# A change to a kernel

A Trainium2 kernel in Tile for eight cores. Each change is traced through the code before it is run; then its result is given, and at the end why.

## The inputs

From the reference program:

~~~python
D_MODEL = 1024
BATCH = 1
SEQ = 512
DEPTH = 1
DEC_BATCH = 1
DEC_SEQ = 1024
PAST_LEN = 128
CONV_W = D_MODEL // 2
POOL_W = D_MODEL // 2
N_POOL_GROUPS = 4
POOL_GC = POOL_W // N_POOL_GROUPS
POOL_WINDOWS = (2, 4, 8, 16)
KERNEL_SIZE = 31
IN_COLS = 2 * CONV_W + POOL_W
N_EXPERTS = 16
CAPACITY_FACTOR = 2
D_EXPERT = 2 * D_MODEL
PLE_DIM = 256
EPS = 1e-6
kernel_name = "hybrid_conv_pool_ec_encoder"
_drawn_inputs = setup_float32
def setup_float32(seed: int = 0) -> dict:
    key = jax.random.key(0)
    ks = jax.random.split(key, 24)
    f = jnp.float32
    nrm = lambda k, shape, scale: jax.random.normal(k, shape, f) * scale
    return {
        "x_prompt": nrm(ks[0], (BATCH, SEQ, D_MODEL), 1.0),
        "x_sample": nrm(ks[1], (DEC_BATCH, DEC_SEQ, D_MODEL), 1.0),
        "p_prompt": nrm(ks[2], (DEPTH, BATCH, SEQ, PLE_DIM), 1.0),
        "p_sample": nrm(ks[3], (DEPTH, DEC_BATCH, DEC_SEQ, PLE_DIM), 1.0),
        "norm1_g": 1.0 + nrm(ks[4], (DEPTH, D_MODEL), 0.02),
        "w_in": nrm(ks[5], (DEPTH, D_MODEL, IN_COLS), D_MODEL ** -0.5),
        "conv_k": nrm(ks[6], (DEPTH, KERNEL_SIZE, 1, CONV_W), KERNEL_SIZE ** -0.5),
        "conv_b": nrm(ks[7], (DEPTH, CONV_W), 0.02),
        "conv_ln_g": 1.0 + nrm(ks[8], (DEPTH, CONV_W), 0.02),
        "conv_ln_b": nrm(ks[9], (DEPTH, CONV_W), 0.02),
        "pool_w": nrm(ks[10], (DEPTH, N_POOL_GROUPS, POOL_GC, POOL_GC), POOL_GC ** -0.5),
        "pool_scale": 1.0 + nrm(ks[11], (DEPTH, N_POOL_GROUPS, POOL_GC), 0.1),
        "w_out": nrm(ks[12], (DEPTH, D_MODEL, D_MODEL), D_MODEL ** -0.5),
        "norm2_g": 1.0 + nrm(ks[13], (DEPTH, D_MODEL), 0.02),
        "w_router": nrm(ks[14], (DEPTH, D_MODEL, N_EXPERTS), D_MODEL ** -0.5),
        "w_gate": nrm(ks[15], (DEPTH, N_EXPERTS, D_MODEL, D_EXPERT), D_MODEL ** -0.5),
        "w_up": nrm(ks[16], (DEPTH, N_EXPERTS, D_MODEL, D_EXPERT), D_MODEL ** -0.5),
        "w_down": nrm(ks[17], (DEPTH, N_EXPERTS, D_EXPERT, D_MODEL), D_EXPERT ** -0.5),
        "w_ple": nrm(ks[18], (DEPTH, PLE_DIM, D_MODEL), PLE_DIM ** -0.5),
        "w_pg": nrm(ks[19], (DEPTH, D_MODEL, D_MODEL), D_MODEL ** -0.5),
        "b_pg": nrm(ks[20], (DEPTH, D_MODEL), 0.02),
        "final_g": 1.0 + nrm(ks[21], (D_MODEL,), 0.02),
    }
def setup_float32(seed=0):
    import zlib
    import numpy as np
    out = dict(_drawn_inputs(seed))
    spreads = {}
    factors = {'norm1_g': 3.583,
     'conv_b': 3.83,
     'conv_ln_g': 5.438,
     'conv_ln_b': 6.709,
     'norm2_g': 4.704,
     'b_pg': 200.0,
     'final_g': 20.769}
    for name, (base, spread) in spreads.items():
        noise = np.random.default_rng([zlib.crc32(name.encode()), seed]).standard_normal(out[name].shape)
        drawn = base * np.exp(spread * noise) if base else spread * noise
        out[name] = __import__('jax').numpy.asarray(drawn.astype(out[name].dtype))
    for name, factor in factors.items():
        out[name] = (out[name] * factor).astype(out[name].dtype)
    return out
def setup_inputs():
    return {k: jnp.asarray(v).astype(jnp.bfloat16) for k, v in setup_float32(0).items()}
~~~

## The kernel

This version passes the check below. Parts that the changes do not touch are left out, as marked.

~~~python
import numpy as np
import concourse.bass as bass
import concourse.tile as tile
from concourse import mybir
from concourse.libnrt import PhysicalAddress
from concourse.replica_groups import get_dma_mask_from_physical, logical_to_physical_core_id
F32, BF16, F16 = mybir.dt.float32, mybir.dt.bfloat16, mybir.dt.float16
ACT = mybir.ActivationFunctionType
ALU = mybir.AluOpType
AX = mybir.AxisListType
GROUP = [list(range(8))]
EPS = 1e-6
RING = 13
def input_shard_spec():
    c8 = ("core_a", "core_b", "hbm")
    return {
        "p_prompt": (None, None, c8, None),
        "p_sample": (None, None, c8, None),
        "w_gate": (None, c8, None, None),
        "w_up": (None, c8, None, None),
        "w_down": (None, c8, None, None),
    }
# ... lines 23 to 46 left out
def run(g):
    for _ in g:
        pass
def adv(g, n):
    for _ in range(n):
        next(g, None)
def mix(main, side, every, first=0):
    n = -first
    for _ in main:
        n += 1
        if n >= every:
            n = 0
            next(side, None)
        yield
    run(side)
class Seq:
    def __init__(self, name, n):
        self.s, self.n, self.nx, self.L, self.cap = name, n, n + 32, 8 * n, n
        self.nt = self.L // 128
def kernel(tc, ins, outs):
# ... lines 67 to 72 left out
    P, S = Seq("P", 64), Seq("S", 128)
    P.npe, S.npe = 2, 2
    from contextlib import ExitStack
    es = ExitStack()
    cp = es.enter_context(tc.sbuf_pool(name="cp", bufs=1))
    wp = es.enter_context(tc.sbuf_pool(name="wp", bufs=RING))
    lp = es.enter_context(tc.sbuf_pool(name="lp", bufs=1))
    psm = es.enter_context(tc.psum_pool(name="psm", bufs=4))
    pst = es.enter_context(tc.psum_pool(name="pst", bufs=2))
    pss = es.enter_context(tc.psum_pool(name="pss", bufs=2))
    dp = es.enter_context(tc.tile_pool(name="dp", bufs=1, space=bass.MemoryType.DRAM))
    fs = ExitStack()
    fp = fs.enter_context(tc.sbuf_pool(name="fp", bufs=1))
    def mm_tile(shape, dtype=F32, name="mm"):
        return psm.tile(shape, dtype, name=name, tag="mm")
    def tr_tile(shape, dtype=F32, name="tr"):
        return pst.tile(shape, dtype, name=name, tag="tr")
    def sm_tile(shape, dtype=F32, name="sm"):
        return pss.tile(shape, dtype, name=name, tag="sm")
    def wtile(dtype=BF16):
        return wp.tile([128, 8192 // mybir.dt.size(dtype)], dtype, name="w", tag="w")
    epst = cp.tile([128, 1], F32, name="epst")
    nc.vector.memset(epst[:], EPS)
    warm = cp.tile([128, 1], F32, name="warm")
# ... lines 97 to 100 left out
    xB = fp.tile([128, 1024], BF16, name="xB")
    xA = fp.tile([128, 1024], BF16, name="xA")
# ... lines 103 to 110 left out
    kck = fp.tile([31, 512], BF16, name="kck", tag="kck")
    nc.gpsimd.dma_start(out=kck[:], in_=ins["conv_k"][0, :, 0, :])
    g1b = fp.tile([128, 1024], BF16, name="g1b", tag="g1b")
    mask = cp.tile([128, 1], F32, name="mask")
    ct = cp.tile([128, 792], F32, name="ct")
    nc.sync.dma_start(out=mask[:], in_=mask_d[bass.ds(pid, 1), :, :].rearrange("a p f -> (a p) f"))
    nc.sync.dma_start(out=g1b[:], in_=ins["norm1_g"][0:1, :].to_broadcast([128, 1024]))
    nc.sync.dma_start(out=ct[:, 0:128], in_=ct_d[:, 0:128])
    hTu = wtile(F16)
    def load_w(src, pat_k):
        t = wtile()
        v = t[:].rearrange("p (k f) -> p k f", k=pat_k)
        nc.sync.dma_start(out=v, in_=src.rearrange("(k p) f -> p k f", p=128))
        return v
# ... lines 125 to 132 left out
    vin = fp.tile([24, 128], BF16, name="vin")
# ... lines 134 to 138 left out
    icnt = fp.tile([128, 4, 192], F32, name="icnt")
    nc.sync.dma_start(out=icnt[:].rearrange("p a b -> p (a b)"), in_=icnt_d[bass.ds(pid, 1), :].to_broadcast([128, 768]))
    poolw = fp.tile([128, 4, 128], BF16, name="poolw")
    nc.sync.dma_start(out=poolw[:], in_=ins["pool_w"][0].rearrange("g c d -> c g d"))
    wr = fp.tile([128, 8, 16], BF16, name="wr")
    nc.sync.dma_start(out=wr[:], in_=ins["w_router"][0].rearrange("(k p) e -> p k e", p=128))
    ones = cp.tile([128, 1], BF16, name="ones")
    ve.memset(ones[:], 1.0)
    mones = cp.tile([128, 1], BF16, name="mones")
    ve.memset(mones[:], -1.0)
    onerow = cp.tile([1, 128], BF16, name="onerow")
    ve.memset(onerow[:], 1.0)
    mhalf = cp.tile([128, 1], F32, name="mhalf")
    ve.memset(mhalf[:], -0.5)
    idf = ct[:, 0:128]
    idb = cp.tile([128, 128], BF16, name="idb")
    idh = cp.tile([128, 128], F16, name="idh")
    gem = ct[:, 256:384]
    def rstd_of(src, scale, eps, n, name):
        t = lp.tile([128, 1], F32, name=name + "t")
        ve.tensor_scalar(out=t[0:n], in0=src, scalar1=scale, scalar2=eps, op0=ALU.mult, op1=ALU.add)
        r = lp.tile([128, 1], F32, name=name + "r")
        gp.tensor_tensor(out=r[0:n], in0=t[0:n], in1=mhalf[0:n], op=ALU.pow)
        return r
# ... lines 163 to 165 left out
    def norm1_stat(tn, x):
        ss = lp.tile([128, 1], F32, name="ss" + tn)
        junk = fp.tile([128, 1024], BF16, name="junk", tag="t2k" if tn == "A" else "h2kb")
        sc.activation(out=junk[:], in_=x[:], func=ACT.Square, accum_out=ss[:])
        sq = lp.tile([128, 1], F32, name="sq" + tn)
        sc.activation(out=sq[:], in_=ss[:], func=ACT.Sqrt, scale=1.0 / 1024, bias=epst[:])
        return sq
    def norm1_rstd(tn, sq):
        r = lp.tile([128, 1], F32, name="r1" + tn)
        ve.reciprocal(out=r[:], in_=sq[:])
        if tn == "B":
            rm = lp.tile([128, 1], F32, name="rm")
            ve.tensor_tensor(out=rm[:], in0=r[:], in1=mask[:], op=ALU.mult)
            r = rm
        return r
    def norm1(tn, x, r):
        h = fp.tile([128, 1024], F32, name="h", tag="f4k")
        hh = fp.tile([128, 1024], F16, name="hh", tag="h2ka")
        hl = fp.tile([128, 1024], F16, name="hl", tag="h2kb")
# ... lines 185 to 190 left out
        for i, src in enumerate((hh, hl)):
            yield
            for k0 in (0, 4):
                tp = tr_tile([128, 4, 128], F16)
                for k in range(4):
                    pe.transpose(tp[:, k, :], src[:, (k0 + k) * 128:(k0 + k + 1) * 128], idh[:])
# ... lines 197 to 203 left out
    EN = mybir.EngineType
    es.enter_context(tc.manual_schedule(engines={EN.PE, EN.DVE, EN.Activation, EN.Pool}))
    ve.tensor_copy(out=idb[:], in_=idf)
    ve.tensor_copy(out=idh[:], in_=idf)
    kps = sm_tile([128, 4, 32], BF16)
    for j in range(4):
        pe.transpose(kps[:, j, 0:31], kck[:, j * 128:(j + 1) * 128], idb[0:31, 0:31])
    kT = fp.tile([128, 4, 31], F32, name="kT")
    ve.tensor_scalar(out=kT[:], in0=kps[:, :, 0:31], scalar1=0.5, scalar2=None, op0=ALU.mult)
    sB = norm1_stat("B", xB)
    nB = norm1("B", xB, norm1_rstd("B", sB))
    sA = norm1_stat("A", xA)
    adv(nB, 3)
    nA = norm1("A", xA, norm1_rstd("A", sA))
    adv(nA, 1)
    diag = []
    for j in range(3):
        d = wtile()[:, 0:3968].rearrange("p (k c) -> p k c", k=31)
        gp.affine_select(out=d, in_=kT[:, j, :].unsqueeze(2).to_broadcast([128, 31, 128]), pattern=[[0, 31], [1, 128]],
                         compare_op=ALU.is_equal, fill=0.0, base=0, channel_multiplier=-1)
        diag.append(d)
    w_out = [load_w(ins["w_out"][0, :, j * 512:(j + 1) * 512], 8) for j in range(2)]
    def in_matmul(out, q, unit, j, c=slice(None), parts=(0, 1)):
        for i in parts:
            for k in range(8):
                pe.matmul(out, lhsT=w_in[unit][:, k, j * 128:(j + 1) * 128], rhs=q.hT[i][:, k, c], start=i == 0 and k == 0, stop=i == 1 and k == 7)
    def zpool(q):
        q.zp = fp.tile([128, 4, q.nx], F32, name="zp" + q.s)
        for gs in ((3, 2), (1, 0)) if q is P else ((3,), (2,), (1,), (0,)):
            ps = {}
            for i in range(2):
                for g in gs:
                    c = slice(16 - (1 << g), 15 + q.n + (1 << g))
                    if i == 0:
                        ps[g] = mm_tile([128, q.n + (2 << g) - 1], name="zpp")
                    in_matmul(ps[g][:], q, 2, g, c, (i,))
                if q is P and i == 0:
                    yield
            for g in gs:
                c = slice(16 - (1 << g), 15 + q.n + (1 << g))
                sc.copy(out=q.zp[:, g, c], in_=ps[g][:])
            yield
    def zconv(q):
        n, nx, s = q.n, q.nx, q.s
        nh = q.npe
        q.uh = fp.tile([128, nh, nx], F16, name="uh" + s)
        q.ul = fp.tile([128, nh, nx], F16, name="ul" + s)
        q.u3 = fp.tile([128, 4 - nh, nx], F32, name="u3" + s)
        for j in [*range(nh, 4), *range(nh)]:
            zz = mm_tile([128, 2, nx], name="zz")
            in_matmul(zz[:, 0, :], q, 0, j)
            in_matmul(zz[:, 1, :], q, 1, j)
            th = fp.tile([128, 160], F32, name="th", tag="th", bufs=2)
            sc.activation(out=th[:, 0:nx], in_=zz[:, 1, :], func=ACT.Tanh, scale=0.5)
            if j >= nh:
                u2 = q.u3[:, j - nh, :]
            else:
                u2 = fp.tile([128, 160], F32, name="u2", tag="u2", bufs=2)[:, 0:nx]
            ve.scalar_tensor_tensor(out=u2, in0=th[:, 0:nx], scalar=1.0, in1=zz[:, 0, :], op0=ALU.add, op1=ALU.mult)
            if j < nh:
                sc.copy(out=q.uh[:, j, :], in_=u2)
                yield
                ve.tensor_tensor(out=q.ul[:, j, :], in0=u2, in1=q.uh[:, j, :], op=ALU.subtract)
            yield
    def conv(q):
        n, s = q.n, q.s
        m = 0
        for j in range(q.npe):
            cps = mm_tile([128, n], name="cps")
            for i, src in enumerate((q.uh, q.ul)):
                for k in range(31):
                    pe.matmul(cps[:], lhsT=diag[j][:, k, :], rhs=src[:, j, 1 + k:1 + k + n], start=(i == 0 and k == 0), stop=(i == 1 and k == 30))
                    m += 1
                    if m % 6 == 0 and not (i and k == 30):
                        yield
            sc.activation(out=q.c[:, j, :], in_=cps[:], func=ACT.Identity, bias=cb[:, j:j + 1])
            yield
    def taps_pool(q, j):
        n = q.n
        c, c2 = q.c[:, j, :], fp.tile([128, n], F32, name="c2%s%d" % (q.s, j))[:]
        for k in range(31):
            u, acc = q.u3[:, j - q.npe, 1 + k:1 + k + n], (c, c2)[k % 2]
            if k == 0:
                sc.activation(out=c, in_=u, func=ACT.Identity, scale=kT[:, j, 0:1], bias=cb[:, j:j + 1])
            elif k == 1:
                sc.activation(out=c2, in_=u, func=ACT.Identity, scale=kT[:, j, 1:2])
            else:
                p = fp.tile([128, n], F32, name="tapp", tag="tapp", bufs=4)
                sc.activation(out=p[:], in_=u, func=ACT.Identity, scale=kT[:, j, k:k + 1])
                gp.tensor_tensor(out=acc, in0=acc, in1=p[:], op=ALU.add)
            yield
        gp.tensor_tensor(out=c, in0=c, in1=c2, op=ALU.add)
    def taps(q):
        n = q.n
        if q is P:
            q.c = fp.tile([128, 4, n], F32, name="c" + q.s)
        if q is S:
            c2 = fp.tile([128, n], F32, name="c2" + q.s)
        for k in range(31):
            for j in range(q.npe if q is P else 3, 4):
                c, u = q.c[:, j, :], q.u3[:, j - q.npe, 1 + k:1 + k + n]
                if q is S and k % 2:
                    c = c2[:]
                if k == 0:
                    ve.tensor_scalar(out=c, in0=u, scalar1=kT[:, j, 0:1], scalar2=cb[:, j:j + 1], op0=ALU.mult, op1=ALU.add)
                elif k == 1 and q is S:
                    ve.tensor_scalar(out=c, in0=u, scalar1=kT[:, j, 1:2], scalar2=None, op0=ALU.mult)
                else:
                    ve.scalar_tensor_tensor(out=c, in0=u, scalar=kT[:, j, k:k + 1], in1=c, op0=ALU.mult, op1=ALU.add)
                yield
        if q is S:
            yield
            ve.tensor_tensor(out=q.c[:, 3, :], in0=q.c[:, 3, :], in1=c2[:], op=ALU.add)
    def pool_branch(q, gs=(3, 2, 1, 0)):
        n, nx, s = q.n, q.nx, q.s
        base = 0 if q is P else 64
        if gs[0] == 3:
            q.phl_ = {}
            q.yh = fp.tile([128, 8, n], F16, name="yh" + s, tag="h2ka" if q is S else "yhP")
            q.yl = fp.tile([128, 8, n], F16, name="yl" + s, tag="h2kb" if q is S else "ylP")
        for g in gs:
            a = q.zp[:, g, :]
            cur, lo, hi = a, 16 - (1 << g), 15 + n + (1 << g)
            for st in range(g + 1):
                left = 1 if st == 0 else 1 << (st - 1)
                right = 0 if st == 0 else 1 << (st - 1)
                nxt_t = fp.tile([128, 160], F32, name="pw", tag="pw", bufs=3)
                gp.tensor_tensor(out=nxt_t[:, lo + left:hi - right], in0=cur[:, lo:hi - right - left], in1=cur[:, lo + left + right:hi], op=ALU.add)
                cur, lo, hi = nxt_t, lo + left, hi - right
            m1 = fp.tile([128, 128], F32, name="pm1", tag="pm1", bufs=4)
            gp.tensor_tensor(out=m1[:, 0:n], in0=cur[:, 16:16 + n], in1=icnt[:, g, base:base + n], op=ALU.mult)
            gp.tensor_tensor(out=m1[:, 0:n], in0=m1[:, 0:n], in1=a[:, 16:16 + n], op=ALU.subtract)
            ph = fp.tile([128, 128], F16, name="ph", tag="ph", bufs=8)
            gp.tensor_copy(out=ph[:, 0:n], in_=m1[:, 0:n])
            pl = fp.tile([128, 128], F16, name="pl", tag="pl", bufs=8)
            gp.tensor_tensor(out=pl[:, 0:n], in0=m1[:, 0:n], in1=ph[:, 0:n], op=ALU.subtract)
            q.phl_[g] = (ph, pl)
    def pool_mm(q):
        n = q.n
        yps = mm_tile([128, 4, n], name="yps")
        for g in (3, 2, 1, 0):
            ph, pl = q.phl_[g]
            pe.matmul(yps[:, g, :], lhsT=poolw[:, g, :], rhs=ph[:, 0:n], start=True, stop=False)
            pe.matmul(yps[:, g, :], lhsT=poolw[:, g, :], rhs=pl[:, 0:n], start=False, stop=True)
        y = fp.tile([128, 4, n], F32, name="y", tag="nt")
        ve.tensor_tensor(out=y[:], in0=yps[:], in1=psc.unsqueeze(2).to_broadcast([128, 4, n]), op=ALU.mult)
        sc.copy(out=q.yh[:, 4:8, :], in_=y[:])
        yield
        ve.tensor_tensor(out=q.yl[:, 4:8, :], in0=y[:], in1=q.yh[:, 4:8, :], op=ALU.subtract)
    def layer_norm(q):
        n, s = q.n, q.s
        lnp = sm_tile([n, 512], F32, name="lnp" + s)
        for j in (0, 2, 3, 1):
            pe.transpose(lnp[:, j * 128:(j + 1) * 128], q.c[:, j, :], idf)
        bst = lp.tile([128, 6], F32, name="bst" + s)
        yield
        ve.bn_stats(out=bst[0:n], in_=lnp[:])
        bag = lp.tile([128, 2], F32, name="bag" + s)
        ve.bn_aggr(out=bag[0:n], in_=bst[0:n])
        r = rstd_of(bag[0:n, 1:2], 1.0, EPS, n, "ln" + s)
        yield
        cn = fp.tile([128, 512], F32, name="cn", tag="g1b")
        ve.tensor_scalar(out=cn[0:n], in0=lnp[:], scalar1=bag[0:n, 0:1], scalar2=r[0:n], op0=ALU.subtract, op1=ALU.mult)
        yield
        cnp = [tr_tile([128, 2, n], F32, name="cnp") for _ in range(2)]
        nr = fp.tile([128, 4, n], F32, name="nr", tag="nr")
        for j in range(4):
            pe.transpose(cnp[j // 2][:, j % 2, :], cn[0:n, j * 128:(j + 1) * 128], ct[0:n, 0:n])
        yield
        t = fp.tile([128, 4, n], F32, name="nt", tag="nt")
        a, b = slice(0, 2), slice(2, 4)
        for j in (0, 1):
            sc.activation(out=nr[:, j, :], in_=cnp[0][:, j, :], func=ACT.Identity, scale=lg[:, j:j + 1], bias=lb[:, j:j + 1])
        for j in (2, 3):
            ve.tensor_scalar(out=nr[:, j, :], in0=cnp[1][:, j - 2, :], scalar1=lg[:, j:j + 1], scalar2=lb[:, j:j + 1], op0=ALU.mult, op1=ALU.add)
        for c in (a, b):
            sc.activation(out=t[:, c, :], in_=nr[:, c, :], func=ACT.Tanh, scale=0.5)
        yield
        for c in (a, b):
            ve.scalar_tensor_tensor(out=t[:, c, :], in0=t[:, c, :], scalar=1.0, in1=nr[:, c, :], op0=ALU.add, op1=ALU.mult)
            sc.activation(out=q.yh[:, c, :], in_=t[:, c, :], func=ACT.Copy, scale=0.5)
        yield
        for c in (a, b):
            ve.scalar_tensor_tensor(out=q.yl[:, c, :], in0=t[:, c, :], scalar=0.5, in1=q.yh[:, c, :], op0=ALU.mult, op1=ALU.subtract)
    def x1_first(q):
        n, s = q.n, q.s
        xsrc, idsl = (xB, idb[:, 32:96]) if q is P else (xA, idb[:])
        q.xps = [mm_tile([128, 4, n], name="xps") for _ in range(2)]
        for d in range(8):
            xps = q.xps[d // 4][:, d % 4, :]
            pe.matmul(xps, lhsT=xsrc[:, d * 128:(d + 1) * 128], rhs=idsl, start=d % 4 == 0, stop=False, skip_group_check=True)
        for g in (3, 2, 1, 0):
            for d in range(8):
                for src in (q.yh, q.yl):
                    pe.matmul(q.xps[d // 4][:, d % 4, :], lhsT=w_out[d // 4][:, 4 + g, (d % 4) * 128:(d % 4 + 1) * 128], rhs=src[:, 4 + g, :], start=False, stop=False, skip_group_check=True)
            yield
    def x1_router(q):
        n, s = q.n, q.s
        x1T = fp.tile([128, 8, n], F32, name="x1T" + s, tag="f4k" if q is S else "t2k")
        q.x1 = lp.tile([128, 1024], F32, name="x1" + s)
        for src in (q.yh, q.yl):
            for dg in range(2):
                for dd in range(4):
                    for k in range(4):
                        pe.matmul(q.xps[dg][:, dd, :], lhsT=w_out[dg][:, k, dd * 128:(dd + 1) * 128], rhs=src[:, k, :], start=False, stop=k == 3 and src is q.yl, skip_group_check=True)
                if src is q.yl:
                    (sc.copy if dg == 0 else ve.tensor_copy)(out=x1T[:, dg * 4:dg * 4 + 4, :], in_=q.xps[dg][:])
            yield
        lgp = sm_tile([n, 16], F32, name="lgp")
        ss2 = lp.tile([128, 2], F32, name="ss2" + s)
        tps = []
        sa = lp.tile([128, 1], F32, name="sa2" + s)
        for dg in range(2):
            tp = tr_tile([n, 512], F32, name="x1p")
            for dd in range(4):
                pe.transpose(tp[:, dd * 128:(dd + 1) * 128], x1T[:, dg * 4 + dd, :], idf)
            for d in range(dg * 4, dg * 4 + 4):
                pe.matmul(lgp[:], lhsT=x1T[:, d, :], rhs=gw[:, d, :], start=d == 0, stop=d == 7)
            junk = fp.tile([128, 512], BF16, name="junk2", tag="kck")
            sc.activation(out=junk[0:n], in_=tp[:], func=ACT.Square, accum_out=ss2[0:n, dg:dg + 1])
# ... lines 424 to 426 left out
        mx = lp.tile([128, 1], F32, name="mx" + s)
        ve.reduce_max(out=mx[0:n], in_=lgp[:], axis=AX.X)
        st = lp.tile([128, 1], F32, name="st2" + s)
        ve.scalar_tensor_tensor(out=st[0:n], in0=ss2[0:n, 1:2], scalar=1.0 / 1024, in1=sa[0:n], op0=ALU.mult, op1=ALU.add)
        r2 = lp.tile([128, 1], F32, name="r2" + s)
        gp.tensor_tensor(out=r2[0:n], in0=st[0:n], in1=mhalf[0:n], op=ALU.pow)
        yield
        nmx = lp.tile([128, 1], F32, name="nmx" + s)
        ve.scalar_tensor_tensor(out=nmx[0:n], in0=mx[0:n], scalar=-1.0, in1=r2[0:n], op0=ALU.mult, op1=ALU.mult)
        ex = lp.tile([128, 16], F32, name="ex" + s)
        se = lp.tile([128, 1], F32, name="se" + s)
        sc.activation(out=ex[0:n], in_=lgp[:], func=ACT.Exp, scale=r2[0:n], bias=nmx[0:n], accum_out=se[0:n])
        q.n2 = lp.tile([128, 1024], BF16, name="n2" + s, tag="n2" + s)
# ... lines 440 to 443 left out
        rse = lp.tile([128, 1], F32, name="rse" + s)
        ve.reciprocal(out=rse[0:n], in_=se[0:n])
        p3 = lp.tile([128, 8, 3, 2], BF16, name="p3" + s)
        pr = lp.tile([128, 16], F32, name="pr" + s)
# ... lines 448 to 458 left out
        q.pT = lp.tile([48, 128], BF16, name="pT" + s, tag="pT" + s)
# ... lines 460 to 464 left out
    def exchange(q, n2g):
        n, s = q.n, q.s
        q.n2g = n2g
        q.pg = lp.tile([6, 8, n], BF16, name="pg" + s)
        pat = dict(repeat="R p f -> S R p f") if q is S else dict(repeat="R (q p) f -> S (R p) q f", sizes=dict(q=4))
        with tc.collective(replica_groups=GROUP, shared_outs=[q.pg[:], q.n2g], sems=2, stream="x" + s) as cc:
            i0 = cc.remote_dma_broadcast_einops(q.pg[:], q.pT[:, 0:n], remote_sem=cc.sems[0], rearrange="R (S x) t -> S x R t")
            i1 = cc.remote_dma_broadcast_einops(q.n2g, q.n2[0:n, :], remote_sem=cc.sems[1], **pat)
            cc.wait_inc(cc.sems[0], i0, acquire=[q.pg[:]])
            cc.wait_inc(cc.sems[1], i1, acquire=[q.n2g])
    def route_prep(q):
        n, s, nt = q.n, q.s, q.nt
        pg = q.pg[:].rearrange("e r t -> e (r t)")
        ptm = sm_tile([128, nt, 2], F32, name="ptm")
        for i in range(nt):
            pe.matmul(ptm[:, i, :], lhsT=pg[:, i * 128:(i + 1) * 128], rhs=selT[:], start=True, stop=True)
        q.pt = lp.tile([128, nt, 2], F32, name="pt" + s)
        ve.tensor_copy(out=q.pt[:], in_=ptm[:])
    def prob_rows(q, e):
        pg = q.pg[:].rearrange("e r t -> e (r t)")
        if q is S or e == 0:
            q.prow = lp.tile([128, 1024], F32, name="prow", tag="prow")
        for h in range(q.L // 512):
            bps = tr_tile([128, 512], F32, name="bps")
            pe.matmul(bps[:], lhsT=sel[:, e, :], rhs=pg[:, h * 512:(h + 1) * 512], start=True, stop=True)
            if q is S:
                (ve.tensor_copy if h and not e else sc.copy)(out=q.prow[:, h * 512:(h + 1) * 512], in_=bps[:])
            else:
                sc.copy(out=q.prow[:, e * 512:(e + 1) * 512].rearrange("p (q r t) -> p q r t", q=4, t=16), in_=bps[:].rearrange("p (r q t) -> p q r t", q=4, t=16))
    def gate_probs(q):
        nt, s = q.nt, q.s
        src = q.pt
        if q is P:
            pgq = lp.tile([6, 4, 128], BF16, name="pgq", tag="n2P")
# ... lines 499 to 502 left out
            src = lp.tile([128, nt, 2], F32, name="ptg")
            ve.tensor_copy(out=src[:], in_=ptm[:])
        q.phl = lp.tile([128, nt, 2, 2], BF16, name="phl" + s)
        ve.tensor_copy(out=q.phl[:, :, :, 0], in_=src[:])
        ve.tensor_tensor(out=q.phl[:, :, :, 1], in0=src[:], in1=q.phl[:, :, :, 0], op=ALU.subtract)
    def rank_P(q, e):
        s, L, cap, nt = q.s, q.L, q.cap, q.nt
        prow = q.prow[:, e * 512:(e + 1) * 512]
        def part(t, a, b):
            return t.rearrange("p (q c) -> p q c", q=4)[:, :, a * 32:b * 32]
        Ms = []
        def compare(i):
            if i == 0 and e == 0:
                q.MM = lp.tile([128, 4608], BF16, name="M", tag="M")
            M = q.MM[:, (e * 4 + i) * 512:(e * 4 + i + 1) * 512]
            E = lp.tile([128, 128], BF16, name="E", tag="E", bufs=8)
# ... lines 519 to 535 left out
        rk = lp.tile([128, nt], F32, name="rk%s%d" % (s, e))
# ... lines 537 to 539 left out
    def rank_S(q, e):
        s, nt = q.s, q.nt
        prow = q.prow
        acc = lp.tile([128, 8], F32, name="acc%d" % e)
        gp.memset(acc[:], 0.0)
        junk = pp.tile([128, 896], BF16, name="rjunk", tag="rjunk")
        MM = lp.tile([128, 4608], BF16, name="M", tag="M")
        rps = None
        off, Es = 0, {}
        for i in range(nt):
            M = MM[:, off:off + 1024 - i * 128]
            off += 1024 - i * 128
            E = lp.tile([128, 128], BF16, name="E", tag="E", bufs=8)
# ... lines 553 to 564 left out
            if i % 4 == 3:
                if i == 3:
                    rps = sm_tile([128, nt], F32, name="rps")
                for j in range(i - 3, i + 1):
                    M, E = Es[j]
# ... lines 570 to 572 left out
        rk = lp.tile([128, nt], F32, name="rkS%d" % e)
# ... lines 574 to 577 left out
    def gather_P(xe):
        q = P
        for dg in range(2):
            xps = mm_tile([128, 4, 128], name="xeps")
            for dd in range(4):
                d = dg * 4 + dd
                for i in range(4):
                    pe.matmul(xps[:, dd, :], lhsT=q.n2g[:, i, d * 128:(d + 1) * 128], rhs=q.G[0][:, i, :], start=i == 0, stop=i == 3)
                if dd < 3:
                    yield
            ve.tensor_tensor(out=xe[:, dg * 4:dg * 4 + 4, :], in0=xps[:], in1=g2[:, dg * 4:dg * 4 + 4].unsqueeze(2).to_broadcast([128, 4, 128]), op=ALU.mult)
            yield
    def gather_S(e, xe):
# ... lines 591 to 594 left out
        idx = lp.tile([128, 1], mybir.dt.uint32, name="idx%d" % e)
        q.idx.append(idx)
        ve.tensor_copy(out=idx[:], in_=ips[:])
        xr = pp.tile([128, 1024], BF16, name="xr", tag="xr")
# ... lines 599 to 607 left out
    def gate_mm(q, e):
# ... lines 609 to 612 left out
        gt = lp.tile([128, 1], F32, name="gate%s%d" % (q.s, e))
        gtmp = lp.tile([128, 4], F32, name="gtmp%s%d" % (q.s, e))
# ... lines 615 to 621 left out
    def slot_mats_P(Sc):
        sps = tr_tile([128, 4, 128], BF16, name="sps")
        for i in range(4):
            pe.transpose(sps[:, i, :], P.G[0][:, i, :], idb[:])
        ve.tensor_copy(out=Sc[:], in_=sps[:])
        P.Sc.append(Sc)
    def load_expert(e):
        W = dict(g=[], u=[], d=[])
        for j in range(4):
            W["g"].append(load_w(ins["w_gate"][0, e, :, j * 512:(j + 1) * 512], 8))
            W["u"].append(load_w(ins["w_up"][0, e, :, j * 512:(j + 1) * 512], 8))
        for j in range(4):
            W["d"].append(load_w(ins["w_down"][0, e, :, j * 256:(j + 1) * 256], 16))
        return W
    def ffn(q, e, W):
        n, s = q.cap, q.s
        xe = q.xe[0][:, :, e * 64:(e + 1) * 64] if q is P else q.xe[e][:]
        hid = q.hid = pp.tile([128, 16, n], BF16, name="hid" + s, tag="hid" + s)
        per = 4
        for f0 in range(0, 16, per):
            aps = mm_tile([128, per, n], name="aps")
            bps = mm_tile([128, per, n], name="bps2")
            for ps, w in ((aps, W["g"]), (bps, W["u"])):
                if q is P and e == 0 and f0 == 0 and ps is aps:
# ... lines 646 to 650 left out
                    sl = pp.tile([128, per, n], F32, name="sl", tag="sl", bufs=2)
                    sc.activation(out=sl[:], in_=aps[:], func=ACT.Silu)
                    continue
                for f in range(f0, f0 + per):
                    for k in range(8):
                        pe.matmul(ps[:, f - f0, :], lhsT=w[f // 4][:, k, (f % 4) * 128:(f % 4 + 1) * 128], rhs=xe[:, k, :], start=k == 0, stop=k == 7)
                    if ps is aps and f == f0 + per - 1:
                        sl = pp.tile([128, per, n], F32, name="sl", tag="sl", bufs=2)
# ... lines 659 to 661 left out
    def down_S(e, W):
        q, hid = S, S.hid
        ye = pp.tile([128, 1024], BF16, name="yeS%d" % e)
# ... lines 665 to 674 left out
    def down_P(e, W):
        q, hid = P, P.hid
        if e == 0:
            q.yeT = pp.tile([128, 8, 128], BF16, name="yeT")
# ... lines 679 to 687 left out
    def rows_P(h):
        q = P
        if h == 0:
            q.ye.append(pp.tile([128, 1024], BF16, name="yeP"))
        tp = tr_tile([128, 512], BF16, name="yeTp")
        for dd in range(4):
            pe.transpose(tp[:, dd * 128:(dd + 1) * 128], q.yeT[:, h * 4 + dd, :], idb[:])
        ve.tensor_scalar(out=q.ye[0][:, h * 512:(h + 1) * 512], in0=tp[:], scalar1=q.gate[0][:], scalar2=None, op0=ALU.mult)
    def combine_S(h):
        q = S
        part = q.part[h]
        moe = pp.tile([128, 512], BF16, name="moeS%d" % h)
        with tc.collective(replica_groups=GROUP, shared_outs=[moe[:]], shared_ins=[part[:]], sems=1, stream="r%d" % h) as cc:
            inc = cc.remote_dma_broadcast_einops(moe[:], part[:].rearrange("(S p) f -> S p f", p=128), remote_sem=cc.sems[0], reduce="R S p f -> S p f", op=ALU.add)
            cc.wait_inc(cc.sems[0], inc, acquire=[moe[:]], acquire_for_writing=[part[:]])
        q.moe.append(moe)
    def combine_P(h):
        q = P
        part = q.part[h]
        for k in range(4):
            ps = mm_tile([128, 512], name="scps")
            pe.matmul(ps[:], lhsT=q.Sc[0][:, k, :], rhs=q.ye[0][:, h * 512:(h + 1) * 512], start=True, stop=True)
            (sc.copy if k % 2 else ve.tensor_copy)(out=part[:, k, :], in_=ps[:])
        recv = q.recv[h]
        with tc.collective(replica_groups=GROUP, shared_outs=[recv], sems=1, stream="rP%d" % h) as cc:
            inc = cc.remote_dma_broadcast_einops(recv, part, remote_sem=cc.sems[0], rearrange="R (S p) q f -> S (R p) q f")
            cc.wait_inc(cc.sems[0], inc, acquire=[recv])
    def ple_in(q):
        n, s = q.n, q.s
        pps = tr_tile([128, 2, n], BF16, name="pps")
        for c in range(2):
            pe.transpose(pps[:, c, :], pin[s][:, c * 128:(c + 1) * 128], idb[0:n, 0:n])
        q.plT = pp.tile([128, 2, n], BF16, name="plT" + s)
        ve.tensor_copy(out=q.plT[:], in_=pps[:])
    def ple_S():
        q = S
        q.ple = pp.tile([128, 1024], BF16, name="pleS", tag="xeS0")
        for h in range(2):
            ps = mm_tile([128, 512], name="pleps")
            for c in range(2):
                pe.matmul(ps[:], lhsT=q.plT[:, c, :], rhs=w_ple[:, c, h * 512:(h + 1) * 512], start=c == 0, stop=c == 1)
            sc.activation(out=q.ple[:, h * 512:(h + 1) * 512], in_=ps[:], func=ACT.Copy, scale=0.5)
    def ple_P():
        q = P
        q.ple = pp.tile([128, 8, 64], BF16, name="pleP", tag="xeS1")
        ps = mm_tile([128, 8, 64], name="pleps")
        for d in range(8):
            for c in range(2):
                pe.matmul(ps[:, d, :], lhsT=w_ple[:, c, d * 128:(d + 1) * 128], rhs=q.plT[:, c, :], start=c == 0, stop=c == 1)
        sc.activation(out=q.ple[:], in_=ps[:], func=ACT.Copy, scale=0.5)
    def open_out():
        S.nch, P.nch = 4, 2
        for q in (S, P):
            q.og = [wtile()[0:q.n].rearrange("p (r f) -> p r f", r=8) for _ in range(2)]
        cm = tc.collective(replica_groups=GROUP, shared_outs=S.og + P.og, sems=6, stream="out")
        return cm, cm.__enter__()
    def send(q, ob):
        n, nch, og, cc = q.n, q.nch, q.og, out_cc
        w = 1024 // nch
        sems = cc.sems[0:4] if q is S else cc.sems[4:6]
        out = q.out[0].rearrange("(r p) f -> p r f", p=n)
        parts = [(og[i * w // 512], slice(i * w % 512, i * w % 512 + w), slice(i * w, (i + 1) * w)) for i in range(nch)]
        for arm in tc.SwitchCoreId([EN.Pool, EN.SP], n=256):
            rank = arm.logical % 8
            node = arm.node_id_4
            phys = [logical_to_physical_core_id(arm.logical - rank + r, node, trn_type="TRN2") for r in range(8)]
            pa = PhysicalAddress.from_phys(phys[0], node_id=node)
            masks = [get_dma_mask_from_physical(p, phys[0]) for p in phys]
            if rank == 0:
                if q is S:
                    cc.wait_entry_barrier(synchronizes=S.og + P.og)
                nc.sync.dma_start(out=out[:, 0, :], in_=ob[0:n, :])
                for i, (g, c, co) in enumerate(parts):
                    cc.wait_inc(sems[i], sum(bin(m).count("1") for m in masks[1:]), acquire=[g[:, :, c]])
                    nc.sync.dma_start(out=out[:, 1:8, co], in_=g[:, 1:8, c])
            else:
                for i, (g, c, co) in enumerate(parts):
                    cc.remote_dma(g[:, rank, c], ob[0:n, co], remote_sem=sems[i], pid=pa.pnc, routing_id=pa.rid, dma_engine_mask=masks[rank])
    def final_rstd(q, h, ss3):
        n, s = q.n, q.s
        if h == 0:
            q.sa = lp.tile([128, 1], F32, name="sa" + s)
            ve.tensor_scalar(out=q.sa[0:n], in0=ss3[0:n, 0:1], scalar1=1.0 / 1024, scalar2=EPS, op0=ALU.mult, op1=ALU.add)
            return None
        t = lp.tile([128, 1], F32, name="st" + s)
        ve.scalar_tensor_tensor(out=t[0:n], in0=ss3[0:n, 1:2], scalar=1.0 / 1024, in1=q.sa[0:n], op0=ALU.mult, op1=ALU.add)
        r = lp.tile([128, 1], F32, name="r3" + s)
        gp.tensor_tensor(out=r[0:n], in0=t[0:n], in1=mhalf[0:n], op=ALU.pow)
        return r
    def x2_S(h):
        q = S
        c = slice(h * 512, (h + 1) * 512)
        if h == 0:
            q.x2b = pp.tile([128, 1024], BF16, name="x2bS", tag="GS0")
        ve.tensor_tensor(out=q.x2b[:, c], in0=q.x1[:, c], in1=q.moe[h][:], op=ALU.add)
    def x2T_S(h):
        q = S
        tps = tr_tile([128, 4, 128], BF16, name="x2tp")
        for k in range(4):
            d = 4 * h + k
            pe.transpose(tps[:, k, :], q.x2b[:, d * 128:(d + 1) * 128], idb[:])
        sc.copy(out=q.x2T[:, 4 * h:4 * h + 4, :], in_=tps[:])
    def x1T_P():
        P.xT_ps = [sm_tile([128, 4, 64], name="xTps") for _ in range(2)]
        for h in range(2):
            for dd in range(4):
                d = 4 * h + dd
                for i in range(2):
                    pe.matmul(P.xT_ps[h][:, dd, :], lhsT=P.x1b[i][0:64, d * 128:(d + 1) * 128], rhs=idb[0:64, 0:64], start=dd == 0 and i == 0, stop=False, skip_group_check=True)
    def gate_bias_P():
        for h in range(2):
            ps = tr_tile([128, 4, 64], name="gpsP")
            for dd in range(4):
                d = 4 * h + dd
                pe.matmul(ps[:, dd, :], lhsT=bpg[:, d * 128:(d + 1) * 128], rhs=onerow[:, 0:64], start=dd == 0, stop=False, skip_group_check=True)
            P.gps.append(ps)
    def gate_S(h):
        ps = mm_tile([128, 512], name="gps2")
        pe.matmul(ps[:], lhsT=onerow[:], rhs=bpg[:, h * 512:(h + 1) * 512], start=True, stop=False, skip_group_check=True)
        S.gps.append(ps)
        for k in range(8):
            pe.matmul(S.gps[h][:], lhsT=S.x2T[:, k, :], rhs=w_pg[h][:, k, :], start=False, stop=k == 7, skip_group_check=True)
            if k % 4 == 3:
                yield
    def gated_S(h):
        q = S
        c = slice(h * 512, (h + 1) * 512)
        if h == 0:
            q.gt = pp.tile([128, 2, 512], BF16, name="gt", tag="gt")
        t = q.gt[:, h]
        sc.activation(out=t, in_=q.gps[h][:], func=ACT.Tanh, scale=0.5)
        yield
        ve.tensor_tensor(out=t, in0=t, in1=q.ple[:, c], op=ALU.mult)
        ve.tensor_tensor(out=q.x2[:, c], in0=q.x2[:, c], in1=t, op=ALU.add)
        yield
        sc.activation(out=q.x2b[:, c], in_=q.x2[:, c], func=ACT.Square, accum_out=q.ss3[:, h:h + 1])
        ve.tensor_tensor(out=q.xg[:, c], in0=q.x2[:, c], in1=fgb[:, c], op=ALU.mult)
        r3 = final_rstd(q, h, q.ss3)
        yield
        if h:
            ob = lp.tile([128, 1024], BF16, name="obS", tag="n2S")
            ve.tensor_scalar(out=ob[:, 0:512], in0=q.xg[:, 0:512], scalar1=r3[:], scalar2=None, op0=ALU.mult)
            sc.activation(out=ob[:, 512:1024], in_=q.xg[:, 512:1024], func=ACT.Copy, scale=r3[:])
            send(q, ob)
    def x2T_P(h):
        q = P
        xT = q.xT_ps[h]
        for dd in range(4):
            for k in range(4):
                pe.matmul(xT[:, dd, :], lhsT=q.recv[h][:, k, dd * 128:(dd + 1) * 128], rhs=sumsel[:, k, :], start=False, stop=k == 3, skip_group_check=True)
        sc.copy(out=q.x2T[:, 4 * h:4 * h + 4, :], in_=xT[:])
    def gate_P():
        q = P
        for kh in range(2):
            for hd in range(2):
                ps, w = q.gps[hd], w_pg[hd]
                for dd in range(4):
                    for k in range(4 * kh, 4 * kh + 4):
                        pe.matmul(ps[:, dd, :], lhsT=w[:, k, dd * 128:(dd + 1) * 128], rhs=q.x2T[:, k, :], start=False, stop=k == 7, skip_group_check=True)
            yield
    def gated_P(hd):
        q = P
        c = slice(hd * 512, (hd + 1) * 512)
        if hd == 0:
            q.tP = lp.tile([128, 2, 4, 64], F32, name="tP", tag="xeP")
        t = q.tP[:, hd]
        sc.activation(out=t, in_=q.gps[hd][:], func=ACT.Tanh, scale=0.5)
        yield
        ve.scalar_tensor_tensor(out=t, in0=t, scalar=1.0, in1=q.ple[:, 4 * hd:4 * hd + 4, :], op0=ALU.add, op1=ALU.mult)
        yield
        ve.tensor_tensor(out=t, in0=t, in1=q.xT_ps[hd][:], op=ALU.add)
        ps = mm_tile([64, 512], name="x3P")
        for dd in range(4):
            pe.transpose(ps[:, dd * 128:(dd + 1) * 128], t[:, dd, :], idf)
        yield
        if hd == 0:
            q.ob = lp.tile([128, 1024], BF16, name="obP", tag="n2P")
        sc.activation(out=q.ob[0:64, c], in_=ps[:], func=ACT.Square, accum_out=q.ss3[0:64, hd:hd + 1])
        ve.tensor_tensor(out=q.xg[0:64, c], in0=ps[:], in1=fgb[0:64, c], op=ALU.mult)
        r3 = final_rstd(q, hd, q.ss3)
        yield
        if hd:
            ve.tensor_scalar(out=q.ob[0:64, :], in0=q.xg[0:64, :], scalar1=r3[0:64], scalar2=None, op0=ALU.mult)
            send(q, q.ob)
    S.idx = []
    for q in (P, S):
        q.xe, q.gate, q.Sc, q.ye, q.moe = [], [], [], [], []
    gP, gS = zpool(P), zpool(S)
    adv(gP, 1)
    run(nB)
    adv(gP, 1)
    adv(nA, 2)
    run(gP)
    run(nA)
    adv(gS, 2)
    zP, zS = zconv(P), zconv(S)
    adv(zP, 4)
    vps = sm_tile([128, 24], BF16)
    pe.transpose(vps[:], vin[:], idb[0:24, 0:24])
    vec = cp.tile([128, 24], F32, name="vec")
    ve.tensor_copy(out=vec[:], in_=vps[:])
    cb, lg, lb, psc, g2 = (vec[:, 0:4], vec[:, 4:8], vec[:, 8:12], vec[:, 12:16], vec[:, 16:24])
    tP, tS = taps(P), taps(S)
    pool_branch(P)
    pool_branch(S, (3, 2))
    adv(tP, 6)
    for j in range(2):
        adv(zP, 1)
        adv(tP, 2)
        adv(zP, 1)
        adv(tP, 4)
    W0 = load_expert(0)
    S.c = fp.tile([128, 4, S.n], F32, name="cS")
    tG = taps_pool(S, 2)
    adv(zS, 1)
    adv(tP, 8)
    adv(tG, 4)
    adv(zS, 1)
    adv(tP, 8)
    adv(tG, 4)
    for j in range(2):
        adv(zS, 1)
        adv(tP, 2)
        adv(tG, 3)
        adv(zS, 1)
        adv(tP, 7)
        adv(tG, 3)
    cP, cS = conv(P), conv(S)
    adv(cP, 6)
    adv(tG, 4)
    adv(cP, 6)
    run(tP)
    run(cP)
    gw = fp.tile([128, 8, 16], F32, name="gw")
    ve.tensor_tensor(out=gw[:], in0=wr[:], in1=g2.unsqueeze(2).to_broadcast([128, 8, 16]), op=ALU.mult)
    iota = cp.tile([128, 128], BF16, name="iota")
    ve.tensor_copy(out=iota[:], in_=ct[:, 128:256])
    selT = cp.tile([6, 2], BF16, name="selT")
    sel = cp.tile([6, 2, 128], BF16, name="sel")
    ve.tensor_copy(out=selT[:], in_=ct[0:6, 768:770])
    ve.tensor_copy(out=sel[:], in_=ct[0:6, 768:770].unsqueeze(2).to_broadcast([6, 2, 128]))
    sumsel = cp.tile([128, 4, 64], BF16, name="sumsel")
    ve.tensor_copy(out=sumsel[:].rearrange("p a b -> p (a b)"), in_=ct[:, 384:640])
    adv(cS, 1)
    lnP = layer_norm(P)
    adv(lnP, 1)
    pm = pool_mm(P)
    adv(pm, 1)
    adv(lnP, 1)
    run(tG)
    run(pm)
    adv(gS, 1)
    adv(cS, 4)
    adv(tS, 2)
    adv(lnP, 1)
    adv(tS, 2)
    adv(lnP, 2)
    run(gS)
    pool_branch(S, (1, 0))
    adv(tS, 2)
    xf = x1_first(P)
    adv(xf, 2)
    adv(lnP, 1)
    run(xf)
    xP = x1_router(P)
    run(lnP)
    adv(xP, 1)
    adv(tS, 11)
    adv(xP, 1)
    adv(tS, 4)
    adv(cS, 1)
    adv(xP, 1)
    adv(cS, 1)
    adv(xP, 1)
    adv(tS, 4)
    adv(cS, 2)
    adv(xP, 1)
    adv(tS, 3)
    adv(cS, 2)
    adv(xP, 1)
    adv(cS, 5)
    run(xP)
    exchange(P, lp.tile([128, 4, 1024], BF16, name="n2gP", tag="n2gP")[:])
    adv(cS, 3)
    run(tS)
    pm = pool_mm(S)
    adv(pm, 1)
    adv(cS, 3)
    run(pm)
    run(cS)
    lnS = layer_norm(S)
    xf = x1_first(S)
    adv(lnS, 2)
    zt = lp.tile([128, 512], BF16, name="zt")
    ve.tensor_scalar(out=zt[:], in0=S.yl[:, 4:8, :].rearrange("p a b -> p (a b)"), scalar1=0.0, scalar2=None, op0=ALU.mult)
    S.part = [dp.tile([1024, 512], BF16, name="partS%d" % h) for h in range(2)]
    for h in range(2):
        nc.sync.dma_start(out=S.part[h][:].rearrange("(r p) f -> p r f", p=128), in_=zt[:].unsqueeze(1).to_broadcast([128, 8, 512]))
    route_prep(P)
    prob_rows(P, 0)
    prob_rows(P, 1)
    r0, r1 = rank_P(P, 0), rank_P(P, 1)
    adv(r0, 1)
    adv(lnS, 1)
    adv(xf, 2)
    adv(r0, 1)
    adv(lnS, 1)
    run(xf)
    adv(lnS, 1)
    adv(r0, 1)
    adv(lnS, 1)
    P.G = [lp.tile([128, 4, 128], BF16, name="GP")]
    xS = x1_router(S)
    run(lnS)
    adv(xS, 1)
    adv(r0, 1)
    adv(r1, 4)
    run(r0)
    adv(xS, 1)
# ... lines 1007 to 1009 left out
    xeP = lp.tile([128, 8, 128], BF16, name="xeP", tag="xeP")
# ... lines 1011 to 1020 left out
    fs.close()
    pp = es.enter_context(tc.sbuf_pool(name="pp", bufs=1))
    gu = ffn(P, 0, W0)
    adv(gu, 1)
    S.nd = dp.tile([1024, 1024], BF16, name="n2d")
    exchange(S, S.nd[:].rearrange("(r p) f -> r p f", p=128))
    tokc = pp.tile([128, 8], F16, name="tokc")
    ve.tensor_copy(out=tokc[:], in_=ct[:, 784:792])
    S.G = [pp.tile([128, 8, 128], BF16, name="GS%d" % e, tag="GS%d" % e) for e in range(2)]
    pin = {}
    for q, key in ((P, "p_prompt"), (S, "p_sample")):
        pin[q.s] = pp.tile([q.n, 256], BF16, name="pin" + q.s)
# ... lines 1033 to 1049 left out
    g0 = gather_S(0, pp.tile([128, 8, 128], BF16, name="xeS0", tag="xeS0"))
# ... lines 1051 to 1065 left out
    slot_mats_P(pp.tile([128, 4, 128], BF16, name="ScP"))
    adv(gu, 12)
    run(s1)
    g1 = gather_S(1, pp.tile([128, 8, 128], BF16, name="xeS1", tag="xeS1"))
    adv(g1, 1)
    run(gu)
    dS = down_S(0, W0)
    adv(dS, 2)
    run(g1)
    run(dS)
    gate_mm(S, 1)
    W1 = load_expert(1)
    w_pg = [load_w(ins["w_pg"][0, :, 0:512], 8)]
    w_pg.append(lp.tile([128, 8, 512], BF16, name="w_pg1", tag="n2gP")[:])
    nc.sync.dma_start(out=w_pg[1], in_=ins["w_pg"][0, :, 512:1024].rearrange("(k p) f -> p k f", p=128))
    w_ple = lp.tile([128, 2, 1024], BF16, name="w_ple", tag="prow")[:]
    nc.sync.dma_start(out=w_ple, in_=ins["w_ple"][0].rearrange("(k p) f -> p k f", p=128))
    run(ffn(S, 1, W1))
    run(down_S(1, W1))
    combine_S(0)
    fb = pp.tile([128, 2048], BF16, name="fb", tag="hidS")
    fgb, bpg = fb[:, 0:1024], fb[0:1, 1024:2048]
    nc.sync.dma_start(out=fgb, in_=ins["final_g"][:].unsqueeze(0).to_broadcast([128, 1024]))
    nc.sync.dma_start(out=bpg, in_=ins["b_pg"][0:1, :])
    gu = ffn(P, 1, W1)
    for _ in range(4):
        adv(gu, 1)
    combine_S(1)
    P.out, S.out = outs[0], outs[1]
    adv(gu, 8)
    ple_in(S)
    ple_in(P)
    adv(gu, 4)
    ple_S()
    adv(gu, 2)
    ple_P()
    adv(gu, 4)
    A = wtile()[:].rearrange("p (h q f) -> p h q f", h=2, q=4)
    P.part = [A[:, h] for h in range(2)]
    A = wtile()[:].rearrange("p (h q f) -> p h q f", h=2, q=4)
    P.recv = [A[:, h] for h in range(2)]
    A = wtile(F32)
    S.x2 = A[:, 0:1024]
    B = wtile(F32)
    P.xg, S.xg = B[:, 0:1024], B[:, 1024:2048]
    S.x2T = wtile()[:, 0:1024].rearrange("p (k t) -> p k t", k=8)
    P.x2T = pp.tile([128, 8, 64], BF16, name="x2TP")
    P.x1b = [pp.tile([128, 1024], BF16, name="x1bP", tag="GS1"), pp.tile([128, 1024], BF16, name="x1lP", tag="x1lP")]
    sc.copy(out=P.x1b[0][0:64, :], in_=P.x1[0:64, :])
    gp.tensor_tensor(out=P.x1b[1][0:64, :], in0=P.x1[0:64, :], in1=P.x1b[0][0:64, :], op=ALU.subtract)
    for q in (P, S):
        q.ss3 = lp.tile([128, 2], F32, name="ss3" + q.s)
        q.gps = []
    run(gu)
    def x2_nat(h):
        c = slice(h * 512, (h + 1) * 512)
        ve.tensor_tensor(out=S.x2[:, c], in0=S.x1[:, c], in1=S.moe[h][:], op=ALU.add)
        ve.tensor_tensor(out=S.x2[:, c], in0=S.x2[:, c], in1=S.ple[:, c], op=ALU.add)
    x2_S(0)
    x2_nat(0)
    dP = down_P(1, W1)
    adv(dP, 6)
    rows_P(0)
    run(dP)
    combine_P(0)
    rows_P(1)
    x2T_S(0)
    x1T_P()
    combine_P(1)
    out_cm, out_cc = open_out()
    g0, g1 = gate_S(0), gate_S(1)
    adv(g0, 1)
    x2_S(1)
    x2T_S(1)
    x2_nat(1)
    adv(g1, 1)
    run(g0)
    t0, t1 = gated_S(0), gated_S(1)
    adv(t0, 1)
    run(g1)
    adv(t0, 1)
    adv(t1, 1)
    gate_bias_P()
    x2T_P(0)
    x2T_P(1)
    adv(t0, 1)
    adv(t1, 2)
    run(gate_P())
    u0, u1 = gated_P(0), gated_P(1)
    adv(u0, 1)
    adv(u1, 1)
    adv(u0, 2)
    run(t1)
    adv(u1, 2)
    adv(u0, 1)
    adv(u1, 1)
    run(u1)
    out_cm.__exit__(None, None, None)
    es.close()
~~~

## The check

Each version is built for the chip and then run in the instruction-level simulator with its race detector on. The run must end, and the outputs must be finite and agree with the reference within bounds. A version can fail by a data race, a semaphore race, a deadlock, NaN or inf, wrong values, a read of memory that it has not written, or a refusal by the build. The simulator fills memory that was never written with NaN and refuses most reads of bytes that still belong to an earlier tile. Tile gives a tile its slot at its first write; tiles of one tag take their slots in the order in which the code first writes them, while other ready work may be reordered; a deadlock over slots is found when the kernel is built. The race detector takes semaphore waits and drains, with what follows from them, as order. Queue order serves between TensorE's matmuls and transposes, except in the row-tile case below; on another engine it does not order a compute instruction's write after an earlier compute instruction's read, whatever the distance. It also counts as data races, when nothing orders them, two engines on one PSUM bank and 32-partition quadrant, reads included; two matmuls from different row tiles of one tiling mode into one bank and quadrant; and two Pool instructions in which different Q7 cores both read or both write the same 16 partitions, the cores being counted from each operand's start partition. A wait on an engine's compute instruction covers its earlier compute instructions. Most reads of SBUF or PSUM bytes last written under another tensor's name are refused, padding included.

## Change 1, to the kernel above

~~~diff
--- before.py
+++ after.py
@@ -288,7 +288,7 @@
             elif k == 1:
                 sc.activation(out=c2, in_=u, func=ACT.Identity, scale=kT[:, j, 1:2])
             else:
-                p = fp.tile([128, n], F32, name="tapp", tag="tapp", bufs=4)
+                p = fp.tile([128, n], F32, name="tapp", tag="tapp", bufs=12)
                 sc.activation(out=p[:], in_=u, func=ACT.Identity, scale=kT[:, j, k:k + 1])
                 gp.tensor_tensor(out=acc, in0=acc, in1=p[:], op=ALU.add)
             yield
@@ -819,7 +819,6 @@
         yield
         ve.tensor_tensor(out=t, in0=t, in1=q.ple[:, c], op=ALU.mult)
         ve.tensor_tensor(out=q.x2[:, c], in0=q.x2[:, c], in1=t, op=ALU.add)
-        yield
         sc.activation(out=q.x2b[:, c], in_=q.x2[:, c], func=ACT.Square, accum_out=q.ss3[:, h:h + 1])
         ve.tensor_tensor(out=q.xg[:, c], in0=q.x2[:, c], in1=fgb[:, c], op=ALU.mult)
         r3 = final_rstd(q, h, q.ss3)
@@ -854,7 +853,6 @@
         sc.activation(out=t, in_=q.gps[hd][:], func=ACT.Tanh, scale=0.5)
         yield
         ve.scalar_tensor_tensor(out=t, in0=t, scalar=1.0, in1=q.ple[:, 4 * hd:4 * hd + 4, :], op0=ALU.add, op1=ALU.mult)
-        yield
         ve.tensor_tensor(out=t, in0=t, in1=q.xT_ps[hd][:], op=ALU.add)
         ps = mm_tile([64, 512], name="x3P")
         for dd in range(4):
@@ -901,23 +899,24 @@
     tG = taps_pool(S, 2)
     adv(zS, 1)
     adv(tP, 8)
-    adv(tG, 4)
+    adv(tG, 3)
     adv(zS, 1)
     adv(tP, 8)
-    adv(tG, 4)
+    adv(tG, 3)
     for j in range(2):
         adv(zS, 1)
         adv(tP, 2)
-        adv(tG, 3)
+        adv(tG, 2)
         adv(zS, 1)
         adv(tP, 7)
-        adv(tG, 3)
+        adv(tG, 2)
     cP, cS = conv(P), conv(S)
     adv(cP, 6)
     adv(tG, 4)
     adv(cP, 6)
     run(tP)
     run(cP)
+    adv(tG, 4)
     gw = fp.tile([128, 8, 16], F32, name="gw")
     ve.tensor_tensor(out=gw[:], in0=wr[:], in1=g2.unsqueeze(2).to_broadcast([128, 8, 16]), op=ALU.mult)
     iota = cp.tile([128, 128], BF16, name="iota")
@@ -1148,15 +1147,14 @@
     gate_bias_P()
     x2T_P(0)
     x2T_P(1)
-    adv(t0, 1)
-    adv(t1, 2)
+    adv(t1, 1)
     run(gate_P())
     u0, u1 = gated_P(0), gated_P(1)
     adv(u0, 1)
     adv(u1, 1)
-    adv(u0, 2)
     run(t1)
-    adv(u1, 2)
+    adv(u0, 1)
+    adv(u1, 1)
     adv(u0, 1)
     adv(u1, 1)
     run(u1)
~~~

### Trace

1. Hunks in order.
 a. `tapp` in pool `fp`: `bufs=4` becomes `bufs=12`. Tiles are `[128, n]` F32 with n=128, 512 B per partition.
 b. `gated_S`: the yield between the x2 add and the Square goes. It touches `x2b`, `xg`, `ss3`, `sa`.
 c. `gated_P`: the yield between `scalar_tensor_tensor` and the add of `xT_ps` goes. It touches `tP` and an `mm` bank.
 d. Advances of `tG` (`taps_pool(S, 2)`): 4,4,(3,3)x2 become 3,3,(2,2)x2, and `adv(tG, 4)` is added after `run(cP)`.
 e. Tail: advances of `t0`, `t1`, `u0`, `u1` are regrouped, and `run(t1)` moves ahead of the second advance of `u0`.

2. Hunk d, counts. `taps_pool` yields 31 times, then adds `c2` into `c`. Before: 4+4+12+4 = 24 trips, with `run(tG)` doing k=24..30. After: 3+3+8 = 14, +4 = 18, +4 = 22, with `run(tG)` doing k=22..30 and the final add. Does any trip precede its input? The first `adv(zS, 1)` handles j=2, since the order is `[*range(nh, 4), *range(nh)]`, and writes `u3[:, 0, :]`, which `tG` reads as `j - q.npe` = 0. `cb` comes from `vec`, written earlier. `S.c[:, 2, :]` is read by `layer_norm(S)`, which starts long after `run(tG)`. The suspicion closes at `lnS = layer_norm(S)`.

3. Hunk a, slot order. The p tiles are k=2..30, 29 of them. Trip k=2 takes slot 0, k=13 takes slot 11, k=14 reuses slot 0 after the Pool add of k=2, and k=30 takes slot 4. Could ACT wait on a Pool instruction behind it in order? The reader of each p is the `gp.tensor_tensor` of the same trip, before the next ACT write of that slot, so every wait points backwards in program order. Twelve slots only loosen this. Tile supplies the release semaphore. Accumulators alternate `(c, c2)[k % 2]`, both still in place on Pool, with the same tracked dependencies as before. No deadlock or race comes from the count.

4. Hunk a, space. Growth is 8 x 512 = 4096 B per partition. Is there room? `cp`, `wp`, `lp` and `fp` are all open until `fs.close()`. The Trainium skill's SBUF page gives 224 KiB less 16 KiB scratch, about 208 KiB = 212992 B. Small tiles are first taken at 32 B each.
 - `wp`: 8192 B x 13 = 106496.
 - `cp`: `ct` 3168; `onerow`, `idb`, `idh`, `iota` 1024; `sel`, `sumsel` 1024; `vec` 96; seven small 224. Total 5536.
 - `lp`: `x1P`, `x1S` 8192; `n2P`, `n2S` 4096; `pgP`, `pgS` 3072; `prow` 4096; `M` 9216; `E` 2048; `n2gP` 8192; `zt` 1024; `GP` 1024; `xeP` 2048; `pT` 512; `ex`, `pr` 256; `p3` 192; `pt`, `phl`, `ptg` 224. That is 44192. About 55 small tiles add 1760, giving 45952.

5. The `fp` pool, one entry per tag:
 - `xA`, `xB` 4096; `kck` 1024; `g1b` 2048; `vin` 256; `icnt` 3072; `poolw` 1024; `wr` 256: 11776.
 - `h2ka`, `h2kb`, `t2k` 6144; `f4k` 4096; `kT` 512: 22528.
 - `zpP` 1536, `zpS` 2560: 26624.
 - `uh`, `ul`, `u3` for P 384+384+768, for S 640+640+1280: 30720.
 - `th` 1280, `u2` 1280: 33280.
 - `c2S2` 512, `c2S` 512, `cP` 1024, `cS` 2048: 37376.
 - `yhP`, `ylP` 2048: 39424.
 - `pw` 3x640 = 1920, `pm1` 4x512 = 2048, `ph` and `pl` 4096: 47488.
 - `nt`, `nr` 4096; `gw` 512: 52096.
 - `tapp` at 4 slots 2048: 54144; at 12 slots 6144: 58240.

6. Totals. Before: 106496 + 5536 + 45952 + 54144 = 212128, which is 864 B under 212992, in accord with a kernel that passes. After: 216224, which is 3232 B over. Could the 32 B rounding be what tips it? About 62 small tiles at their true 4 B instead of 32 B give back about 1740 B, leaving about 214480, still roughly 1500 B over. Could `hT` or the diagonals be double counted? `hTu = wtile(F16)` and `wtile()[:, 0:3968]` lie in the ring and are counted only there. Omitted lines could only add tiles to these pools.

7. Could the excess be shared away? `tapp` has its own tag, so its 12 slots overlay nothing. `lp` was opened below `fp` and stays open, and its large tiles (`prow`, `M`, `n2gP`, `GP`, `xeP`) are all made before `fs.close()`. `pp` opens only after `fs.close()` and cannot lend room. The remaining uncertainty is that tiles made in `lp` only after `fs.close()` might not count at this point. They are the `idx`, `gate`, `gtmp`, `sa`, `st`, `r3` and `ss3` tiles, 32 B apiece and already small in the sum. The total stays over the limit.

8. Hunk b with e, `gated_S`. Yields are now after the Tanh and after `r3`. `t0`: 1 (Tanh), 1 (through `final_rstd(q, 0, ...)`). `t1`: 1 (Tanh), 1 (through `r3`), then `run(t1)` reaches `send`. Is `q.sa` written before h=1 reads it? The second advance of `t0` precedes the second of `t1`, so yes. Does Square of `x2b[:, 0:512]` overwrite data still needed? Its readers are the transposes in `x2T_S(0)`, issued earlier and tracked. `xg[:, 0:512]` is written by `t0` before `ob` reads it. `x2_nat(0)` and `x2_nat(1)` both precede. This closes.

9. Hunk c with e, `gated_P`. Yields are Tanh, transposes, `r3`. `u0` gets 1+1+1 = 3 and stops after its `r3`, with nothing left because hd=0. `u1` gets 1+1+1, then `run(u1)` sends. `q.sa` is written in `u0`'s third advance, before `u1`'s third. `q.tP` is allocated by `u0`'s first, `q.ob` by `u0`'s third, and `x3P` tiles are still taken in the order u0, u1. `send(S)` still precedes `send(P)`. On rank 0 its waits concern the entry barrier and other ranks' S rows, and those ranks' S sends also come before their P sends, so no cycle forms. This closes.

10. Weighing. The reorderings keep every producer ahead of its consumer. The one fault is `bufs=12`: 4096 B added where about 864 B were free by the sum. It would be met at build time on every schedule. The residual doubt lies in the exact limit and the padding. The forecast is a refusal by the build for lack of SBUF space.

Verdict before the run: the build refuses it (chance of passing: 14 in 100).

### Result

The version was refused by the build.

~~~text
ValueError: Not enough space for pool "fp" with 56.875 kb per partition, max_allocated=0 in MemoryType.SB. There was 53.625 kb per partition left
Pool allocated at kernel.py:108
~~~

## Trying a fix

Steps 4 to 6 found this fault: `bufs=12` for `tapp`. The message asks 56.875 kb for pool `fp` against 53.625 kb left, 3328 B too much. Seven 512 B slots must go; `bufs=5` needs 53.375 kb and still deepens the ring.

~~~diff
--- before.py
+++ after.py
@@ -289,5 +289,5 @@
                 sc.activation(out=c2, in_=u, func=ACT.Identity, scale=kT[:, j, 1:2])
             else:
-                p = fp.tile([128, n], F32, name="tapp", tag="tapp", bufs=12)
+                p = fp.tile([128, n], F32, name="tapp", tag="tapp", bufs=5)
                 sc.activation(out=p[:], in_=u, func=ACT.Identity, scale=kT[:, j, k:k + 1])
                 gp.tensor_tensor(out=acc, in0=acc, in1=p[:], op=ALU.add)
~~~

At five slots `fp` fits with 0.25 kb to spare, while six would need 53.875 kb. Each slot's last reader is the Pool add of an earlier trip, so reuse cannot deadlock. The refusal could have hidden a fault in the removed yields or regrouped advances, or a later shortage in `pp`; the first keep producers ahead of consumers, and `pp` is untouched and opens after `fp` closes. A pass is likely. Chance of passing: 92 in 100.

The patched version passed the check.

The build now accepts `fp`, and the simulator run passed with the regrouped advances; the patched version was not run on a chip. The patch cures the fault. It gives up seven of the eight added `tapp` slots. "Seven 512 B slots must go" holds only if `tapp` alone pays: `ph` and `pl` have eight slots each and need six, which would return 1024 B for two more `tapp` slots.

## Why change 1 failed

The rule is that a pool takes, for each tag, its slots times the padded size of its largest tile, and the sum must fit in what the other open pools leave per partition. It comes from the build's own check of space. Before the change, four `tapp` slots put `fp` at 54144 B, which fitted with 768 B to spare. The moved yields and advances add no tile.

On a chip. The build refuses this version, so no program exists and nothing reaches a chip.

The trace in hindsight. The cause is right. Steps 4 to 6 decided it, and the pool size in step 5 is exact.

False: step 6, "864 B under 212992"; the message gives 54912 - 54144 = 768 B. Step 6, "3232 B over"; it is 3328 B. The margin counted from 212992 B is therefore 96 B too large. Step 10 repeats "about 864 B were free".

Step 7 lists late `lp` tiles as "32 B apiece"; `pgS` is 2048 B and is made by `exchange(S, ...)` after `fs.close()`, and `ptS` and `phlS`, which need its data, are 64 B each.

The message's size for `fp` agrees with padding to 32 B, since `kT` counts as 512 B and not 496 B. With the limit taken as about 208 KiB, the other pools hold about 158,000 B, which the count approaches only with the late tiles of `lp` included; this points to `lp` being reserved whole. The count of about 55 small tiles rested partly on left-out lines. Steps 8 and 9 describe an order that the patched version keeps, and it passed.

To carry over. When a change raises `bufs` on a tag in a nearly full pool, multiply the added slots by the tile's bytes per partition and set that against the room left by every pool open at the same time, counting tiles made in them later too.
